# A change to a kernel

A Trainium2 kernel in Tile. Each change is traced through the code before it is run; then its result is given, and at the end why.

## The inputs

From the reference program:

~~~python
D_MODEL = 1024
BATCH = 1
SEQ = 512
DEPTH = 2
HEAD_DIM = 64
HGRN_WIDTH = D_MODEL // 4
HGRN_HEADS = HGRN_WIDTH // HEAD_DIM
HGRN_CHUNK = 64
FOURIER_WIDTH = D_MODEL // 4
FOURIER_GROUPS = FOURIER_WIDTH // HEAD_DIM
ATTN_WIDTH = D_MODEL // 2
ATTN_HEADS = ATTN_WIDTH // HEAD_DIM
MIX_WIDTH = HGRN_WIDTH + FOURIER_WIDTH + ATTN_WIDTH
DILATED_PATTERNS = ((128, 1), (512, 4), (2048, 16))
ROPE_THETA = 10000.0
D_FF = 4 * D_MODEL
RMS_EPS = 1e-6
NEG_BIG = -1e30
IN_SPLITS = (HGRN_WIDTH, HGRN_WIDTH, HGRN_WIDTH, HGRN_WIDTH, HGRN_WIDTH, FOURIER_WIDTH, ATTN_WIDTH, ATTN_WIDTH, ATTN_WIDTH)
IN_WIDTH = sum(IN_SPLITS)
SPLIT_POINTS = [sum(IN_SPLITS[:i + 1]) for i in range(len(IN_SPLITS) - 1)]
kernel_name = "hybrid_hgrn2_fnet_dilated_attn_encoder"
_drawn_inputs = setup_inputs
def setup_inputs(seed: int = 0) -> dict:
    key = jax.random.key(seed)
    ks = jax.random.split(key, 10)
    f32 = jnp.float32
    x = jax.random.normal(ks[0], (BATCH, SEQ, D_MODEL), f32)
    positions = jnp.broadcast_to(jnp.arange(SEQ, dtype=jnp.int32)[None, :], (BATCH, SEQ))
    attn_norm_w = 1.0 + 0.02 * jax.random.normal(ks[1], (DEPTH, D_MODEL), f32)
    w_in = jax.random.normal(ks[2], (DEPTH, D_MODEL, IN_WIDTH), f32) * D_MODEL ** -0.5
    hgrn_lower_bounds = 0.5 * jax.random.normal(ks[3], (DEPTH, 2, HGRN_WIDTH), f32)
    w_out = jax.random.normal(ks[4], (DEPTH, MIX_WIDTH, D_MODEL), f32) * MIX_WIDTH ** -0.5
    mlp_norm_w = 1.0 + 0.02 * jax.random.normal(ks[5], (DEPTH, D_MODEL), f32)
    w_up = jax.random.normal(ks[6], (DEPTH, D_MODEL, D_FF), f32) * D_MODEL ** -0.5
    w_down = jax.random.normal(ks[7], (DEPTH, D_FF, D_MODEL), f32) * D_FF ** -0.5
    final_norm_w = 1.0 + 0.02 * jax.random.normal(ks[8], (D_MODEL,), f32)
    return {"x": x, "positions": positions, "attn_norm_w": attn_norm_w, "w_in": w_in,
            "hgrn_lower_bounds": hgrn_lower_bounds, "w_out": w_out, "mlp_norm_w": mlp_norm_w,
            "w_up": w_up, "w_down": w_down, "final_norm_w": final_norm_w}
def setup_inputs(seed=0):
    import zlib
    import numpy as np
    out = dict(_drawn_inputs(seed))
    spreads = {}
    factors = {'attn_norm_w': 3.82, 'hgrn_lower_bounds': 5.764, 'final_norm_w': 2.994}
    for name, (base, spread) in spreads.items():
        noise = np.random.default_rng([zlib.crc32(name.encode()), seed]).standard_normal(out[name].shape)
        drawn = base * np.exp(spread * noise) if base else spread * noise
        out[name] = __import__('jax').numpy.asarray(drawn.astype(out[name].dtype))
    for name, factor in factors.items():
        out[name] = (out[name] * factor).astype(out[name].dtype)
    return out
~~~

## The kernel

This version passes the check below. Parts that the changes do not touch are left out, as marked.

~~~python
import math
from contextlib import ExitStack
import numpy as np
import concourse.bacc as bacc
import concourse.bass as bass
import concourse.tile as tile
from concourse import mybir
from concourse.bass_utils import run_bass_kernel_spmd
F32 = mybir.dt.float32
FR = mybir.dt.float32r
I32 = mybir.dt.int32
U8 = mybir.dt.uint8
AF = mybir.ActivationFunctionType
OP = mybir.AluOpType
PSUM = bass.MemoryType.PSUM
DRAM = bass.MemoryType.DRAM
D = 1024
S = 512
DEPTH = 2
DFF = 4096
P = 128
KT = D // P
EPS = 1e-6
NEG = -1e30
MAGIC = 12582912.0
NLEV = 5
COLD = 258
LN = (3.0, 3.5, 8.0)
LH = (5.0, 2.5, 2.0, 3.0, 1.0, 2.5)
LA = (5.0, 3.0, 0.8, 1.6)
LM = 2.0
HP = 400
DEEP = 2
START = "dqk{}1"
QUANT = 4
MANUAL = {mybir.EngineType.PE}
BUFS = {"gh": 9, "gm": 8, "ga": 10, "kl": 2, "th": 3, "tq": 3, "ta": 3, "rs": 6, "fss": 4, "ast": 3, "hw": 2,
        "wraw": 3, "wh": 2, "wl": 2, "xh": 1, "xl": 1, "rb": 1, "rr": 1, "pre": 2}
PBUFS = {"mm": 3, "sc": 2, "tr": 2, "pv": 1}
def _split12(a):
    a = np.asarray(a, np.float64)
    m, e = np.frexp(a)
    h = np.ldexp(np.rint(m * 4096.0), e - 12)
    l = (a - h).astype(np.float32).astype(np.float64)
    m, e = np.frexp(l)
    l = np.ldexp(np.rint(m * 4096.0), e - 12)
    return h.astype(np.float32), l.astype(np.float32)
def _constants():
    c = {}
    cf = np.zeros((P, 132), np.float32)
    cf[:, :128] = np.eye(P)
    cf[:, 128] = 1.0 / D
    cf[:64, 129] = 1.0 / 64
    cf[64:, 130] = 1.0 / 64
    inv = (10000.0 ** (-np.arange(0, 64, 2) / 64)).astype(np.float32)
    cf[:, 131] = np.tile(inv, 4)
    c["c_misc"] = cf
    u = np.arange(896)[None, :] - 384
    p = np.arange(P)[:, None]
    d = np.abs(u - p)
    cnt = (d <= 64).astype(int) + ((d % 4 == 0) & (d <= 256)) + (d % 16 == 0)
    lnc = np.full((P, 896), NEG, np.float32)
    lnc[cnt > 0] = np.log(cnt[cnt > 0].astype(np.float64)).astype(np.float32)
    c["c_lnc"] = lnc
    sel = np.zeros((P, 4, P), np.float32)
    for ch in range(4):
        for f in range(32):
            sel[32 * ch + f, ch, f::32] = 1.0
    c["c_sel"] = sel
    m = np.zeros((P, NLEV, 32), np.float32)
    s = (np.arange(P) % 32)[:, None]
    t = np.arange(32)[None, :]
    for lv in range(NLEV):
        b = 1 << lv
        m[:, lv] = (s // (2 * b) == t // (2 * b)) & (s // b != t // b)
    c["c_mask"] = m
    k = np.arange(64)
    ang = 2 * np.pi * (np.outer(k, k) % 64) / 64
    d1 = np.zeros((P, 2, P))
    for g in range(2):
        d1[64 * g:64 * g + 64, 0, 64 * g:64 * g + 64] = np.cos(ang) / 8.0
        d1[64 * g:64 * g + 64, 1, 64 * g:64 * g + 64] = np.sin(ang) / 8.0
    c["c_d1"] = np.stack(_split12(d1))
    tt = np.arange(S)
    sidx = np.arange(COLD)
    ang = 2 * np.pi * (np.outer(tt, sidx) % S) / S
    c2 = np.stack([np.cos(ang), np.sin(ang)]) / math.sqrt(S)
    c2 = c2.reshape(2, 4, P, COLD).transpose(0, 2, 1, 3)
    h, l = _split12(c2)
    c["c_d2"] = np.ascontiguousarray(np.stack([h[0], l[0], h[1], l[1]]).reshape(4, P, 4 * COLD))
    return c
def _inv2pi_parts():
    num = 159154943091895335768883763372514362034459645740456448747667344058896797634226535
    den = 10 ** len(str(num))
    out, tot = [], 0
    for sh in (14, 12, 12, 12, 12):
        num <<= sh
        q = num // den
        num -= q * den
        tot += sh
        out.append(float(q) * 2.0 ** (-tot))
    return out
class Trunk:
    def __init__(self, ctx, tc, t):
        self.tc, self.nc, self.t = tc, tc.nc, t
        pool = lambda name, bufs, **kw: ctx.enter_context(tc.tile_pool(name=name, bufs=bufs, **kw))
        self.cp = pool("cp", 1)
        self.ps = pool("ps", 1, space=PSUM)
        self.dr = pool("dr", 2, space=DRAM)
        self.clk = 0.0
        self.evt = {}
        self.wlist = self.weight_order()
        self.wnext = []
        self.fresh = []
        with tc.manual_schedule(engines=MANUAL):
            self.run()
    def mm(self, out, a, b, **kw):
        n = 1
        for d in out.shape[1:]:
            n *= d
        rate = 2400.0 if b.dtype == FR else 600.0 * 128.0 / max(32, out.shape[0])
        self.clk += max(n / rate, 0.026)
        self.nc.tensor.matmul(out, a, b, **kw)
    def tp(self, out, a, ident):
        self.clk += 0.107
        self.nc.tensor.transpose(out, a, ident)
    def weave(self, streams):
        live = [[g, 0.0] for g in streams]
        while live:
            while self.fresh:
                live.insert(0, [self.fresh.pop(), 0.0])
            times = [self.evt.get(w, 1e9) if isinstance(w, str) else w for _, w in live]
            i = next((i for i, w in enumerate(times) if w <= self.clk), None)
            if i is None:
                i = min(range(len(live)), key=lambda j: times[j])
                assert times[i] < 1e9, [w for _, w in live]
                self.clk = times[i]
            try:
                live[i][1] = next(live[i][0])
            except StopIteration:
                live.pop(i)
    def psum(self, tag, name):
        return self.ps.tile([P, 512], F32, tag=tag, name=name, bufs=PBUFS[tag])
    def buf(self, tag, shape, name, dt=F32):
        return self.cp.tile(shape, dt, tag=tag, name=name, bufs=BUFS[tag])
    def xk(self, k):
        return self.x[k // 2][:, k % 2, :]
    def setup(self):
        nc, cp, t = self.nc, self.cp, self.t
        self.one = cp.tile([P, 1], F32, name="one")
        nc.vector.memset(self.one, 1.0)
        self.preload(AF.Exp, self.one)
        self.nw = cp.tile([P, 2, DEPTH, KT], F32, name="nw")
        nc.sync.dma_start(self.nw, t["nw"])
        lbp = cp.tile([P, DEPTH, 4], F32, name="lbp")
        nc.sync.dma_start(lbp, t["lb"])
        self.lower_bounds(lbp)
        self.new_x("in")
        for k in range(KT):
            nc.sync.dma_start(self.xk(k), t["x"][:, k, :])
            if k == 0:
                self.prefetch()
        self.misc = cp.tile([P, 132], F32, name="misc")
        nc.sync.dma_start(self.misc, t["c_misc"])
        self.ident = self.misc[:, 0:128]
    def preload(self, func, src):
        nc = self.nc
        self.nc.scalar.activation(self.buf("pre", [P, 1], f"pre{len(self.wlist)}_{func.name}"), src, func)
    def setup_mixers(self):
        nc, cp, t = self.nc, self.cp, self.t
        self.lnc = cp.tile([P, 896], F32, name="lnc")
        self.mask = cp.tile([P, NLEV, 32], U8, name="mask")
        pos_i = self.buf("tq", [P, P], "pos_i", I32)
        for c in range(4):
            nc.sync.dma_start(pos_i[32 * c:32 * c + 32], t["pos"][c:c + 1, :].to_broadcast([32, P]))
        mf = self.buf("tq", [P, NLEV, 32], "mask_f")
        nc.sync.dma_start(mf, t["c_mask"])
        sel = self.buf("ga", [P, 4, P], "sel")
        nc.sync.dma_start(sel, t["c_sel"])
        nc.sync.dma_start(self.lnc, t["c_lnc"])
        nc.vector.tensor_copy(self.mask, mf)
        self.rope_args = (pos_i, sel)
    def new_x(self, name):
        self.x = [self.buf("gh", [P, 2, S], f"x_{name}{i}") for i in range(KT // 2)]
    def lower_bounds(self, lbp):
        nc, cp = self.nc, self.cp
        m = cp.tile([P, 4], F32, name="lbm")
        e = cp.tile([P, DEPTH, 4], F32, name="lbe")
        r = cp.tile([P, 4], F32, name="lbr")
        self.lb = cp.tile([P, DEPTH, 4], F32, name="lbv")
        self.oml = cp.tile([P, DEPTH, 4], F32, name="oml")
        nc.vector.tensor_tensor(m, lbp[:, 0], lbp[:, 1], op=OP.max)
        nc.vector.tensor_tensor(e, lbp, m[:, None, :].to_broadcast([P, DEPTH, 4]), op=OP.subtract)
        nc.scalar.activation(e, e, AF.Exp)
        nc.vector.tensor_tensor(r, e[:, 0], e[:, 1], op=OP.add)
        nc.vector.reciprocal(r, r)
        nc.vector.tensor_tensor(e, e, r[:, None, :].to_broadcast([P, DEPTH, 4]), op=OP.mult)
        nc.vector.tensor_tensor(self.lb[:, 0], e[:, 0], e[:, 0], op=OP.subtract)
        nc.vector.tensor_tensor(self.lb[:, 1], e[:, 0], e[:, 1], op=OP.add)
        nc.vector.tensor_tensor(self.lb[:, 1], self.lb[:, 1], e[:, 0], op=OP.subtract)
        nc.vector.tensor_scalar(self.oml, self.lb, -1.0, 1.0, op0=OP.mult, op1=OP.add)
    def rope_tables(self, pos_i, sel):
        nc, cp = self.nc, self.cp
        v = nc.vector
        tl = self.buf("ga", [P, 8, P], "rope_t")
        ang, acc, prod, rnd, a2 = (tl[:, i, :] for i in range(5))
        trig = tl[:, 5:7, :]
        a1 = self.buf("ga", [P, P], "rope_a1", FR)
        v.tensor_copy(ang, pos_i)
        v.tensor_scalar(ang, ang, self.misc[:, 131:132], None, op0=OP.mult)
        v.tensor_copy(a1, ang)
        a1 = a1.bitcast(F32)
        v.tensor_tensor(a2, ang, a1, op=OP.subtract)
        c = _inv2pi_parts()
        v.tensor_scalar(acc, a1, c[4], None, op0=OP.mult)
        for a, k in ((a2, 3), (a1, 3), (a2, 2)):
            v.scalar_tensor_tensor(acc, a, c[k], acc, op0=OP.mult, op1=OP.add)
        for a, k in ((a1, 2), (a2, 1), (a1, 1), (a2, 0), (a1, 0)):
            v.tensor_scalar(prod, a, c[k], None, op0=OP.mult)
            v.tensor_scalar(rnd, prod, MAGIC, MAGIC, op0=OP.add, op1=OP.subtract)
            v.tensor_tensor(prod, prod, rnd, op=OP.subtract)
            v.tensor_tensor(acc, acc, prod, op=OP.add)
        rope = self.buf("ga", [P, 2, S], "rope")
        self.rope = self.dr.tile([P, 2, S], F32, tag="drope", name="drope", bufs=1)
        for i, off in enumerate((0.25, 0.0)):
            if off:
                v.tensor_scalar(prod, acc, off, None, op0=OP.add)
            else:
                v.tensor_copy(prod, acc)
            for _ in range(2):
                v.tensor_scalar(rnd, prod, MAGIC, MAGIC, op0=OP.add, op1=OP.subtract)
                v.tensor_tensor(prod, prod, rnd, op=OP.subtract)
            tr = trig[:, i, :]
            nc.scalar.activation(tr, prod, AF.Sin, scale=2.0 * math.pi)
            ps = self.psum("tr", f"rope_ps{i}")
            for ch in range(4):
                self.mm(ps[:, ch * P:(ch + 1) * P], sel[:, ch, :], tr, start=True, stop=True)
            nc.scalar.activation(rope[:, i, :], ps, AF.Copy)
        nc.scalar.dma_start(self.rope, rope)
    def weight_order(self):
        w, o = self.t, []
        for l in range(DEPTH):
            for i in (4, 0, 1, 5, 2, 3, 6, 7, 8, 9, 10, 11, 12, 13, 18, 19, 14, 15, 16, 17, 20, 21, 22, 23):
                o.append((w["w_in"][l, i], f"in{l}_{i}"))
            for i in range(2):
                o.append((i, f"fc{l}_{i}"))
            for m in range(KT):
                o.append((w["w_out"][l, m], f"wo{l}_{m}"))
            for hf in range(2):
                for f in range(16):
                    o.append((w["w_up"][l, 16 * hf + f], f"up{l}_{16 * hf + f}"))
                if l < DEPTH - 1:
                    for m in range(KT):
                        for c in range(2):
                            o.append((w["w_dn"][hf, m, c], f"dn{l}_{hf}{m}{c}"))
                else:
                    for q in range(4):
                        for c in range(4):
                            o.append((w["w_dt"][hf, q, c], f"dt{l}_{hf}{q}{c}"))
        return o
    def prefetch(self):
        nc = self.nc
        if not self.wlist:
            return
        src, name = self.wlist.pop(0)
        h = self.buf("wh", [P, 1032], f"wh_{name}", FR)
        l = self.buf("wl", [P, 1032], f"wl_{name}", FR)
        if isinstance(src, int):
            nc.gpsimd.dma_start(h, self.t["c_d2"][2 * src])
            nc.gpsimd.dma_start(l, self.t["c_d2"][2 * src + 1])
        else:
            raw = self.buf("wraw", [P, 1024], f"wr_{name}")
            nc.sync.dma_start(raw, src)
            nc.scalar.activation(h[:, :1024], raw, AF.Copy)
            nc.vector.tensor_tensor(l[:, :1024], raw, h[:, :1024].bitcast(F32), op=OP.subtract)
        self.wnext.append((name, h, l))
    def weights(self, name, ahead=True):
        if not self.wnext:
            self.prefetch()
        n, h, l = self.wnext.pop(0)
        assert n == name, (n, name)
        if ahead and not self.wnext:
            self.prefetch()
        return h, l
    def mac3(self, out, triples, start, stop, by_tile=False):
        if by_tile:
            for i, tr in enumerate(triples):
                yield from self.mac3(out, [tr], start and i == 0, stop and i == len(triples) - 1)
                yield 0.0
            return
        seq = [(ah, bh) for ah, al, bh, bl in triples]
        seq += [(ah, bl) for ah, al, bh, bl in triples]
        seq += [(al, bh) for ah, al, bh, bl in triples]
        for i, (a, b) in enumerate(seq):
            self.mm(out, a, b, start=start and i == 0, stop=stop and i == len(seq) - 1, skip_group_check=True)
            if i % QUANT == QUANT - 1:
                yield 0.0
    def rsqrt_small(self, ps, n, name):
        nc = self.nc
        v = nc.vector
        m = self.buf("rs", [P, 8], f"m_{name}")[:, :n]
        s = self.buf("rs", [P, 8], f"s_{name}")[:, :n]
        y = self.buf("rs", [P, 8], f"y_{name}")[:, :n]
        v.tensor_scalar(m, ps, EPS, None, op0=OP.add)
        nc.scalar.activation(s, m, AF.Sqrt)
        v.reciprocal(y, s)
        v.tensor_tensor(s, y, y, op=OP.mult)
        v.tensor_tensor(s, s, m, op=OP.mult)
        v.tensor_scalar(s, s, -0.5, 1.5, op0=OP.mult, op1=OP.add)
        v.tensor_tensor(y, y, s, op=OP.mult)
        return y
    def norm_operands(self, which, layer):
        nc = self.nc
        xh = self.buf("xh", [P, KT, S], f"xh{which}{layer}", FR)
        xl = self.buf("xl", [P, KT, S], f"xl{which}{layer}", FR)
        acc = self.buf("th", [P, S], f"nacc{which}{layer}")
        for k in range(KT):
# ... lines 318 to 336 left out
        ps = self.psum("tr", f"nps{which}{layer}")
# ... lines 338 to 352 left out
    def proj_T(self, name, by_tile=False, tag="mm"):
        h, l = self.weights(name)
        ps = self.psum(tag, f"mm_{name}")
        yield from self.mac3(ps, [(h[:, k * P:(k + 1) * P], l[:, k * P:(k + 1) * P], self.xh[:, k, :], self.xl[:, k, :])
                                  for k in range(KT)], True, True, by_tile)
        return ps
    def proj_tok(self, names, name, xh, xl, evac, tags=("mm", "mm")):
        n = len(tags)
        ps = [self.psum(tag, f"mt_{name}{i}") for i, tag in enumerate(tags)]
# ... lines 362 to 371 left out
    def hgrn_proj(self, layer, p):
        nc = self.nc
        v = nc.vector
        tags = (("mm", "mm", "mm"), ("sc", "sc", "pv"))[p]
        zq = yield from self.proj_T(f"in{layer}_{4 + p}", p == 0, tags[0])
        zz = []
        self.fresh.append(self.hgrn_gates(layer, p, zq, zz))
        for j in range(2):
            zz.append((yield from self.proj_T(f"in{layer}_{2 * p + j}", False, tags[1 + j])))
        self.evt[f"zp{layer}{p}"] = self.clk
# ... lines 382 to 415 left out
    def hgrn_pad(self, lv, k):
        for lo in (0, 64):
            half = lambda z: z[lo:lo + 64].rearrange("p j s -> p (j s)").rearrange("p (n e b) -> p n e b", e=2, b=1 << lv)[:, :, lo // 64, :]
            self.nc.scalar.activation(half(self.kp[lv]), half(k), AF.Copy)
    def hgrn_values(self, layer):
        nc = self.nc
        self.hv = self.buf("gm", [P, 4, 256], f"hv{layer}")
        self.gs = self.buf("gm", [P, 2, S], f"gs{layer}")
        def ev(it, ps):
            nc.scalar.activation(self.hv[:, it, :], ps, AF.Copy, scale=self.rcol[:, it:it + 1])
        yield from self.proj_tok([f"in{layer}_6", f"in{layer}_7"], f"hi{layer}",
                                 lambda k: self.xh[:, k, :], lambda k: self.xl[:, k, :], ev)
        self.evt[f"hv{layer}"] = self.clk + 1.0
    def hgrn_gate(self, layer, p):
        nc = self.nc
        v = nc.vector
        zg = yield from self.proj_T(f"in{layer}_{8 + p}")
        gn = self.buf("th", [P, S], f"hgn{layer}{p}")
        v.tensor_tensor(gn, zg, self.rb, op=OP.mult)
        sg = self.buf("th", [P, S], f"hgs{layer}{p}")
        nc.scalar.activation(sg, gn, AF.Sigmoid)
        v.tensor_tensor(self.gs[:, p, :], gn, sg, op=OP.mult)
        self.evt[f"hg{layer}{p}"] = self.clk + 1.0
    def hgrn_levels(self, layer, p):
# ... lines 440 to 448 left out
        def groups(ps, kk, qq):
            for j in range(2):
                for it in range(4):
                    for g in range(4):
                        c0 = it * P + g * 32
                        cc = j * 128 + it * 32
                        mm(ps[32 * g:32 * g + 32, cc:cc + 32], kk[:, j, c0:c0 + 32], qq[:, j, c0:c0 + 32],
                           start=True, stop=True, skip_group_check=True)
        ps = self.psum(tag, f"hd{layer}{p}")
# ... lines 458 to 460 left out
        at = f.rearrange("p j (a b) -> p j a b", b=P)
# ... lines 462 to 472 left out
                            c0 = it * P + 64 * w
                            cs = slice(c0, c0 + 64)
                            mm(hb[j][64 * w:64 * w + 32, cs], k[0:64, j, c0:c0 + 32], q[0:64, j, cs], start=True, stop=True, skip_group_check=True)
                            mm(hb[j][64 * w + 32:64 * w + 64, cs], k[64:128, j, c0 + 32:c0 + 64], q[64:128, j, cs], start=True, stop=True, skip_group_check=True)
            else:
                for j in range(2):
                    for it in range(4):
                        c0, c1, c2 = it * P, it * P + 64, it * P + 128
                        mm(hb[j][0:64, c1:c2], k[0:64, j, c0:c1], q[0:64, j, c1:c2], start=True, stop=True, skip_group_check=True)
                        mm(hb[j][64:128, c0:c1], k[64:128, j, c1:c2], q[64:128, j, c0:c1], start=True, stop=True, skip_group_check=True)
                for j in range(2):
                    nc.scalar.activation(at[:, j].rearrange("p a b -> p (a b)"), hb[j], AF.Copy)
            nb = S // blk
            te = tot.rearrange("p (n e) -> p n e", e=2)
            if lv > 0:
                new = tots[:, toff:toff + 2 * nb]
                v.tensor_tensor(new, te[:, :, 0], te[:, :, 1], op=OP.mult)
                toff += 2 * nb
                tot = new
                te = tot.rearrange("p (n e) -> p n e", e=2)
            with self.tc.high_priority(offset=HP):
                for z, odd, lo in ((k, 0, 0), (k, 1, 64), (q, 1, 0), (q, 0, 64)):
                    zv = z[lo:lo + 64].rearrange("p j s -> p (j s)").rearrange("p (n e b) -> p n e b", e=2, b=blk)
                    dst = zv[:, :, odd, :]
                    v.tensor_tensor(dst, dst, te[lo:lo + 64, :, 1 - odd, None].to_broadcast([64, nb, blk]), op=OP.mult)
                    if z is k and lo == 64 and lv + 1 < NLEV:
                        self.hgrn_pad(lv + 1, k)
            if lv < NLEV:
                v.copy_predicated(wt.rearrange("p a b c -> p (a b) c"), self.mask[:, lv, None, :].to_broadcast([P, 8, 32]),
                                  ps[:, 0:256].rearrange("p (a c) -> p a c", c=32))
            blk *= 2
            yield self.clk + LH[1]
        af = at.rearrange("p j a b -> p (j a) b")
        for g in range(4):
            gs = slice(32 * g, 32 * g + 32)
            v.tensor_copy(af[gs, :, gs], wt[gs].rearrange("p j a b -> p (j a) b"))
        te = tot.rearrange("p (n e) -> p n e", e=2)
        new = tots[:, toff:toff + 8]
        v.tensor_tensor(new, te[:, :, 0], te[:, :, 1], op=OP.mult)
        new = new.rearrange("p (j a) -> p j a", j=2)
        kt = self.buf("gh", [P, 2, 4, P], f"hkt{layer}{p}")
        st = self.buf("ta", [P, 2, 4, 64], f"hst{layer}{p}")
        nc.gpsimd.memset(st[0:64, :, 0, :], 0.0)
        nc.gpsimd.memset(st[64:128, :, 3, :], 0.0)
        for j in range(2):
            ps = self.psum(tag, f"hk{layer}{p}{j}")
            for a in range(4):
                self.tp(ps[:, a * P:(a + 1) * P], k[:, j, a * P:(a + 1) * P], self.ident)
            nc.scalar.activation(kt[:, j].rearrange("p a b -> p (a b)"), ps, AF.Copy)
        yield self.clk + LH[2]
        yield f"hv{layer}"
        ps = self.psum(("tr", "sc")[p], f"hs{layer}{p}")
        pss = ps.rearrange("p (j a c) -> p j a c", j=2, a=4)
        for j in range(2):
            h = 2 * p + j
            for a in range(3):
                for dr in range(2):
                    lo = 64 * dr
                    mm(pss[lo:lo + 64, j, a + dr, :], kt[:, j, a + dr, lo:lo + 64], self.hv[:, a + dr, 64 * h:64 * h + 64],
                       start=True, stop=True, skip_group_check=True)
        v.tensor_copy(st[0:64, :, 1, :], pss[0:64, :, 0, :])
        v.tensor_copy(st[64:128, :, 2, :], pss[64:128, :, 3, :])
        for j in range(2):
            for a in (1, 2):
                v.scalar_tensor_tensor(st[0:64, j, a + 1, :], st[0:64, j, a, :], new[0:64, j, a:a + 1], pss[0:64, j, a, :],
                                       op0=OP.mult, op1=OP.add)
                b = 3 - a
                v.scalar_tensor_tensor(st[64:128, j, b - 1, :], st[64:128, j, b, :], new[64:128, j, b:b + 1], pss[64:128, j, b, :],
                                       op0=OP.mult, op1=OP.add)
        yield self.clk + LH[3]
        po = self.psum("pv", f"ho{layer}{p}")
        for it in range(4):
            ss = slice(it * P, (it + 1) * P)
            for j in range(2):
                h = 2 * p + j
                mm(po[64 * j:64 * j + 64, ss], self.hv[:, it, 64 * h:64 * h + 64], at[:, j, it, :],
                   start=it == 0, stop=False, skip_group_check=True)
            for j in range(2):
                mm(po[64 * j:64 * j + 64, ss], st[:, j, it, :], q[:, j, ss], start=False, stop=it == 3, skip_group_check=True)
        sq = self.buf("ta", [P, S], f"hsq{layer}{p}")
        nc.scalar.activation(sq, po, AF.Square)
        yield self.clk + LH[4]
        pn = self.psum(("tr", "sc")[p], f"hn{layer}{p}")
        for it in range(4):
            mm(pn[:, 2 * it:2 * it + 2], sq[:, it * P:(it + 1) * P], self.misc[:, 129:131], start=True, stop=True)
        r = self.rsqrt_small(pn[:, 0:8], 8, f"h{layer}{p}")
        yield self.clk + LH[5]
        yield f"hg{layer}{p}"
        pb = self.psum(("tr", "sc")[p], f"hbc{layer}{p}")
        for it in range(4):
            for j in range(2):
                mm(pb[64 * j:64 * j + 64, it * P:(it + 1) * P], r[:, 2 * it + j:2 * it + j + 1].to_broadcast([P, 64]), self.ident,
                   start=True, stop=True, skip_group_check=True)
        rg = self.buf("ta", [P, S], f"hrg{layer}{p}")
        v.tensor_tensor(rg, self.gs[:, p, :], pb, op=OP.mult)
        og = self.buf("ta", [P, S], f"hog{layer}{p}")
        v.tensor_tensor(og, rg, po, op=OP.mult)
        self.mix_in(layer, p, og)
        self.evt[f"ho{layer}{p}"] = self.clk
    def mix_in(self, layer, k, val):
        m = self.buf("gm", [P, 2, S], f"mix{layer}{k}", FR)
        self.nc.scalar.activation(m[:, 0, :], val, AF.Copy)
        self.nc.vector.tensor_tensor(m[:, 1, :], val, m[:, 0, :].bitcast(F32), op=OP.subtract)
        self.mix[k] = m
        self.evt[f"mix{layer}{k}"] = self.clk + LM
    def rope_scale(self, layer):
        nc = self.nc
        self.rr = self.buf("rr", [P, 2, S], f"rr{layer}")
        nc.scalar.dma_start(self.rr, self.rope)
        for i in range(2):
            nc.gpsimd.tensor_tensor(self.rr[:, i, :], self.rr[:, i, :], self.rb, op=OP.mult)
    def attn_qk(self, layer, g, which):
        nc = self.nc
        v = nc.vector
        base = 10 + 4 * g + 2 * which
        p1 = yield from self.proj_T(f"in{layer}_{base}")
        p2 = yield from self.proj_T(f"in{layer}_{base + 1}")
        cos, sin = self.rr[:, 0, :], self.rr[:, 1, :]
        sc = 0.125 if which == 0 else 1.0
        hh = self.buf("ga", [P, 2, S], f"qkh{which}{layer}{g}", FR)
        ll = self.buf("ga", [P, 2, S], f"qkl{which}{layer}{g}", FR)
        dd = self.dr.tile([4, 192, S], F32, tag=f"d{which}", name=f"d{which}{layer}{g}")
        dl = self.dr.tile([4, 64, S], F32, tag="dl", name=f"dl{layer}{g}") if which else None
        for i, (a, b, op) in enumerate(((p1, p2, OP.subtract), (p2, p1, OP.add))):
            ta = self.buf("tq", [P, S], f"ra{which}{layer}{g}{i}")
            tb = self.buf("tq", [P, S], f"rb{which}{layer}{g}{i}")
            v.tensor_tensor(ta, a, cos, op=OP.mult)
            v.tensor_tensor(tb, b, sin, op=OP.mult)
            v.tensor_tensor(ta, ta, tb, op=op)
            nc.scalar.activation(hh[:, i, :], ta, AF.Copy, scale=sc)
            v.scalar_tensor_tensor(ll[:, i, :], ta, sc, hh[:, i, :].bitcast(F32), op0=OP.mult, op1=OP.subtract)
        hs, ls = (b.bitcast(F32).rearrange("p i t -> p (i t)") for b in (hh, ll))
        row = lambda d, a: d[:, a:a + 64, :].rearrange("h (r i) t -> h r (i t)", i=2)
        for a, b in (((64, hs), (128, ls), (0, ls)) if which == 0 else ((0, hs), (64, hs))):
            nc.sync.dma_start(row(dd, a), b)
        if which:
            nc.sync.dma_start(row(dl, 0), ls)
        return dd, dl
    def attn_proj(self, layer, g):
        nc = self.nc
        dq = yield from self.attn_qk(layer, g, 0)
        dk = yield from self.attn_qk(layer, g, 1)
        self.dqk[g] = (dq[0], dk[0], dk[1])
        self.evt[f"dqk{layer}{g}"] = self.clk + 4.0
        va = self.buf("ga", [P, 4, 256], f"va{layer}{g}")
        def ev(it, ps):
            nc.scalar.activation(va[:, it, :], ps, AF.Copy, scale=self.rcol[:, it:it + 1])
        yield from self.proj_tok([f"in{layer}_{18 + 2 * g}", f"in{layer}_{19 + 2 * g}"], f"cv{layer}{g}",
                                 lambda k: self.xh[:, k, :], lambda k: self.xl[:, k, :], ev)
        self.va[g] = va
        self.evt[f"va{layer}{g}"] = self.clk + 1.0
    def attn_load(self, layer, g, pr):
        nc = self.nc
        if pr:
            yield f"qk{layer}{g}0"
        yield f"dqk{layer}{g}"
        hs = slice(2 * pr, 2 * pr + 2)
        qs = self.buf("ga", [P, 2, S], f"qs{layer}{g}{pr}", FR)
        ks = self.buf("ga", [P, 2, S], f"ks{layer}{g}{pr}", FR)
        kl = self.buf("kl", [P, S], f"kl{layer}{g}{pr}", FR)
        dq, dk, dl = self.dqk[g]
        dq2 = dq[hs].rearrange("a r t -> (a r) t")
        nc.gpsimd.dma_start(qs, bass.AP(tensor=dq2.tensor, offset=dq2.offset + 64 * S, ap=[[S, P], [P * S, 2], [1, S]]))
        nc.gpsimd.dma_start(ks, dk[hs, 0:P, :].rearrange("a r t -> r a t"))
        nc.gpsimd.dma_start(kl, dl[hs].rearrange("a r t -> (a r) t"))
        self.qk[g, pr] = (qs, ks, kl)
        self.evt[f"qk{layer}{g}{pr}"] = max(self.clk, self.evt[f"dqk{layer}{g}"]) + LA[0]
    def attn_heads(self, layer):
        nc = self.nc
        v, mm = nc.vector, self.mm
        tiles = [(g, pr, it, j) for g in range(2) for pr in range(2) for it in range(4) for j in range(2)]
        n = len(tiles)
        sc_t, ready, pts, po = {}, {}, {}, {}
        def score(i):
            g, pr, it, j = tiles[i]
            qs, ks, kl = self.qk[g, pr]
            ss = slice(it * P, (it + 1) * P)
            nm = f"{layer}{g}{pr}{j}{it}"
            lo = slice(64 * j, 64 * j + 64)
            sc = self.psum("sc", f"sc{nm}")
            mm(sc, qs[:, j, ss], ks[:, j, :], start=True, stop=False)
            mm(sc, qs[lo, j, ss], kl[lo], start=False, stop=True)
            tt = self.buf("ta", [P, S], f"at{nm}")
            st4 = self.buf("ast", [P, 4], f"ast{nm}")
            v.tensor_tensor_reduce(tt, sc, self.lnc[:, 384 - it * P:384 - it * P + S], 1.0, -3e38, OP.add, OP.max, st4[:, 0:1])
            v.tensor_scalar(st4[:, 1:2], st4[:, 0:1], -1.0, None, op0=OP.mult)
            nc.scalar.activation(tt, tt, AF.Exp, bias=st4[:, 1:2], accum_out=st4[:, 2:3])
            v.reciprocal(st4[:, 3:4], st4[:, 2:3])
            v.tensor_scalar(tt, tt, st4[:, 3:4], None, op0=OP.mult)
            sc_t[i] = tt
            ready[i] = self.clk + LA[1]
        def turn(i):
            g, pr, it, j = tiles[i]
            if j == 0:
                pts[i // 2] = self.buf("ga", [P, 2, 4, P], f"pt{layer}{g}{pr}{it}")
            pt, tt = pts[i // 2], sc_t.pop(i)
            tr = self.psum("tr", f"at_tr{layer}{g}{pr}{j}{it}")
            for jt in range(4):
                self.tp(tr[:, jt * P:(jt + 1) * P], tt[:, jt * P:(jt + 1) * P], self.ident)
            nc.scalar.activation(pt[:, j], tr.rearrange("p (a b) -> p a b", b=P), AF.Copy)
            ready["t", i] = self.clk + LA[2]
        def value(i):
            g, pr, it, _ = tiles[i]
            ss = slice(it * P, (it + 1) * P)
            if it == 0:
                po[g, pr] = self.psum("pv", f"ao{layer}{g}{pr}")
            o, pt, va = po[g, pr], pts.pop(i // 2), self.va[g]
            for jt in range(4):
                for j in range(2):
                    hh = 2 * pr + j
                    mm(o[64 * j:64 * j + 64, ss], va[:, jt, 64 * hh:64 * hh + 64], pt[:, j, jt, :],
                       start=it == 0 and jt == 0, stop=jt == 3, skip_group_check=True)
            if it == 3:
                self.mix_in(layer, 4 + 2 * g + pr, o)
                ready["p"] = self.clk + LA[3]
        never = 1e9
        si = ti = vi = 0
        while vi < n // 2:
# ... lines 691 to 698 left out
            if si < n and si - ti < DEEP and (si // 2 - vi) < 3:
                g, pr, it, j = tiles[si]
                w = 0.0
                if it == 0 and j == 0:
                    w = max(self.evt.get(f"{e}", never) for e in (f"qk{layer}{g}{pr}", f"va{layer}{g}", START.format(layer)))
                if w < never:
                    pick.append((w, 0))
            if not pick:
                yield f"qk{layer}{g}{pr}"
                yield f"va{layer}{g}"
                yield START.format(layer)
                continue
            now = [c for w, c in pick if w <= self.clk]
# ... lines 712 to 723 left out
                score(si)
                si += 1
                if it == 3 and j == 1:
                    self.evt[f"ah{layer}{g}{pr}"] = self.clk
                    if g == 0:
                        self.fresh.append(self.attn_load(layer, 1, pr))
            yield 0.0
    def fourier(self, layer):
        nc, t = self.nc, self.t
        v = nc.vector
        us = []
        d1 = self.buf("tq", [P, 2, 256], f"d1{layer}", FR)
        nc.gpsimd.dma_start(d1, t["c_d1"].rearrange("h p a b -> p h (a b)"))
        for p in range(2):
            pu = yield from self.proj_T(f"in{layer}_{22 + p}")
            u = self.buf("gh", [P, 2, S], f"fu{layer}{p}", FR)
            nc.scalar.activation(u[:, 0, :], pu, AF.Copy)
            v.tensor_tensor(u[:, 1, :], pu, u[:, 0, :].bitcast(F32), op=OP.subtract)
            us.append(u)
        yield self.clk + 1.5
        ab = []
        for it in range(4):
            ps = self.psum("mm", f"f1{layer}{it}")
            ss = slice(it * P, (it + 1) * P)
            for p in range(2):
                yield from self.mac3(ps[:, p * 256:(p + 1) * 256], [(us[p][:, 0, ss], us[p][:, 1, ss], d1[:, 0, :], d1[:, 1, :])], p == 0, True)
            tm = self.buf("th", [P, S], f"ft{layer}{it}")
            nc.scalar.activation(tm, ps, AF.Copy, scale=self.rcol[:, it:it + 1])
            a = self.buf("gh", [P, 2, 2, 256], f"fab{layer}{it}", FR)
            nc.scalar.activation(a[:, 0].rearrange("p a b -> p (a b)"), tm, AF.Copy)
            v.tensor_tensor(a[:, 1].rearrange("p a b -> p (a b)"), tm, a[:, 0].rearrange("p a b -> p (a b)").bitcast(F32), op=OP.subtract)
            ab.append(a)
            yield 0.0
        yield self.clk + 2.5
        pq = [[None, None], [None, None]]
        for i in range(2):
            ch, cl = self.weights(f"fc{layer}_{i}")
            for p in range(2):
                ps = self.psum("mm", f"f2{layer}{p}{i}")
                yield from self.mac3(ps[:, 0:COLD], [(ab[it][:, 0, p, i * P:(i + 1) * P], ab[it][:, 1, p, i * P:(i + 1) * P],
                                                     ch[:, it * COLD:(it + 1) * COLD], cl[:, it * COLD:(it + 1) * COLD]) for it in range(4)], True, True)
                pq[p][i] = ps
                if i == 1:
                    qq = self.buf("th", [P, S], f"fq{layer}{p}")
                    nc.scalar.activation(qq[:, 0:257], pq[p][1][:, 0:257], AF.Copy)
                    yy = self.buf("th", [P, S], f"fy{layer}{p}")
                    v.tensor_tensor(yy[:, 0:257], pq[p][0][:, 0:257], qq[:, 0:257], op=OP.subtract)
                    v.tensor_tensor(yy[:, 511:256:-1], pq[p][0][:, 1:256], qq[:, 1:256], op=OP.add)
                    self.mix_in(layer, 2 + p, yy)
                    yield self.clk + (1.5 if p == 0 else 0.0)
    def side(self, layer):
        yield f"ho{layer}0"
        yield f"ho{layer}1"
        self.fresh.append(self.attn_load(layer, 0, 0))
        self.fresh.append(self.attn_load(layer, 0, 1))
        yield from self.attn_heads(layer)
    def main(self, layer):
        nc = self.nc
        self.mix = [None] * 8
        self.dqk, self.qk, self.va = {}, {}, {}
        self.kp = [self.buf("ga", [P, 2, S], f"kp{layer}{lv}") for lv in range(NLEV)]
        for lv in range(NLEV):
            nc.gpsimd.memset(self.kp[lv], 0.0)
        self.norm_operands(0, layer)
        self.fresh.append(self.norm_stats(0, layer))
        if layer == 0:
            self.setup_mixers()
        yield from self.hgrn_proj(layer, 0)
        yield from self.hgrn_proj(layer, 1)
        yield from self.hgrn_values(layer)
        yield from self.hgrn_gate(layer, 0)
        yield from self.hgrn_gate(layer, 1)
        if layer == 0:
            with self.tc.issue_after(self.late.ins):
                self.rope_tables(*self.rope_args)
        self.rope_scale(layer)
        yield from self.attn_proj(layer, 0)
        yield from self.attn_proj(layer, 1)
        yield from self.fourier(layer)
        yield from self.out_proj(layer)
        yield from self.mlp(layer)
    def out_mac(self, ps, h, l, ks):
        return self.mac3(ps, [(h[:, k * P:(k + 1) * P], l[:, k * P:(k + 1) * P], self.mix[k][:, 0, :], self.mix[k][:, 1, :])
                              for k in ks], 0 in ks, KT - 1 in ks)
    def out_proj(self, layer):
        nc = self.nc
        src = self.t["x"] if layer == 0 else self.spill
        self.new_x(f"a{layer}")
        part = []
        for m in range(KT):
            if m == 0:
                for i in range(2):
                    h, l = self.weights(f"wo{layer}_{i}", i == 0)
                    ps = self.psum("mm", f"mo{layer}{i}")
                    yield from self.out_mac(ps, h, l, (0, 1, 2, 3, 4, 5))
                    part.append((h, l, ps))
                for k in (6, 7):
                    yield f"mix{layer}{k}"
                    yield from self.out_mac(part[0][2], *part[0][:2], (k,))
                self.prefetch()
                ps = part[0][2]
            elif m == 1:
                h, l, ps = part[1]
                yield from self.out_mac(ps, h, l, (6, 7))
            else:
                h, l = self.weights(f"wo{layer}_{m}")
                ps = self.psum("mm", f"mo{layer}{m}")
                yield from self.out_mac(ps, h, l, range(KT))
            xo = self.buf("tq", [P, S], f"xo{layer}{m}")
            nc.sync.dma_start(xo, src[:, m, :])
            nc.vector.tensor_tensor(self.xk(m), xo, ps, op=OP.add)
    def mlp_act(self, layer, f, ps):
        nc = self.nc
        r = self.buf("ta", [P, S], f"mr{layer}{f}")
        nc.vector.scalar_tensor_tensor(r, ps, 0.0, self.rb, op0=OP.max, op1=OP.mult)
        a = self.buf("ga" if f % 16 < 10 else "gm", [P, 2, S], f"ma{layer}{f}", FR)
        nc.scalar.activation(r, r, AF.Square)
        nc.scalar.activation(a[:, 0, :], r, AF.Copy)
        nc.vector.tensor_tensor(a[:, 1, :], r, a[:, 0, :].bitcast(F32), op=OP.subtract)
        return a
    def mlp(self, layer):
        nc = self.nc
        last = layer == DEPTH - 1
        self.norm_operands(1, layer)
        self.fresh.append(self.norm_stats(1, layer))
        if last:
            self.xt = [self.buf("gh", [P, D], f"xtok{it}") for it in range(4)]
            self.fresh.append(self.x_tok())
        for half in range(2):
            a, ps = [], []
            for f in range(16):
                ps.append((yield from self.proj_T(f"up{layer}_{half * 16 + f}", half == 0 and f == 0)))
                if half == 0 and f < 2:
                    continue
                yield f"rb1{layer}"
                while ps:
                    a.append(self.mlp_act(layer, half * 16 + len(a), ps.pop(0)))
            if last:
                if half == 0:
                    yield "xtok"
                if half == 1:
                    fw = self.buf("gm", [P, D], "fw")
                    nc.sync.dma_start(fw, self.t["fw"].to_broadcast([P, D]))
                    xo = [self.buf("gm", [P, D], f"fo{it}") for it in range(4)]
                    ss = [self.buf("fss", [P, 8], f"fss{it}") for it in range(4)]
                for q in range(4):
                    def ev(it, ps, q=q):
                        cs = slice(q * 256, (q + 1) * 256)
                        d = self.xt[it][:, cs]
                        nc.vector.tensor_tensor(d, d, ps, op=OP.add)
                        if half == 1:
                            st = ss[it]
                            o = xo[it][:, cs]
                            nc.scalar.activation(o, d, AF.Square, accum_out=st[:, q:q + 1])
                            if q == 3:
                                r = self.final_scale(it, st)
                            nc.vector.tensor_tensor(o, d, fw[:, cs], op=OP.mult)
                            if 0 < q < 3:
                                nc.vector.tensor_tensor(st[:, q:q + 1], st[:, q:q + 1], st[:, q - 1:q], op=OP.add)
                            if q == 3:
                                nc.scalar.activation(xo[it][:, 0:512], xo[it][:, 0:512], AF.Copy, scale=r)
                                nc.sync.dma_start(self.t["out"][it * P:(it + 1) * P, 0:512], xo[it][:, 0:512])
                                nc.vector.tensor_scalar(xo[it][:, 512:], xo[it][:, 512:], r, None, op0=OP.mult)
                                nc.sync.dma_start(self.t["out"][it * P:(it + 1) * P, 512:], xo[it][:, 512:])
# ... lines 888 to 898 left out
    def x_tok(self):
        nc = self.nc
        yield self.clk + 20.0
        for it in range(4):
            for hf in range(2):
                ps = self.psum("tr", f"xt{it}{hf}")
                for k in range(4):
                    self.tp(ps[:, k * P:(k + 1) * P], self.xk(4 * hf + k)[:, it * P:(it + 1) * P], self.ident)
                nc.vector.tensor_copy(self.xt[it][:, hf * 512:(hf + 1) * 512], ps)
                yield self.clk + 4.0
        self.evt["xtok"] = self.clk
    def final_scale(self, it, st):
        v = self.nc.vector
        m, s, y, e = (st[:, i:i + 1] for i in (4, 5, 6, 7))
        v.tensor_tensor(s, st[:, 2:3], st[:, 3:4], op=OP.add)
        v.tensor_scalar(m, s, 1.0 / D, EPS, op0=OP.mult, op1=OP.add)
        self.nc.scalar.activation(s, m, AF.Sqrt)
        v.reciprocal(y, s)
        v.tensor_tensor(e, y, y, op=OP.mult)
        v.tensor_tensor(e, e, m, op=OP.mult)
        v.tensor_scalar(e, e, -0.5, 1.5, op0=OP.mult, op1=OP.add)
        v.tensor_tensor(y, y, e, op=OP.mult)
        return y
    def run(self):
        self.setup()
        for layer in range(DEPTH):
            self.weave([self.hgrn_levels(layer, 0), self.hgrn_levels(layer, 1), self.side(layer), self.main(layer)])
            if layer + 1 < DEPTH:
                self.spill = self.dr.tile([P, KT, S], F32, tag="spill", name=f"spill{layer}", bufs=1)
                for k in range(KT // 2):
                    self.nc.gpsimd.dma_start(self.spill[:, 2 * k:2 * k + 2, :], self.x[k])
# ... lines 930 to 939 left out
    def chunk_T(w, cols):
        k = w.shape[0] // P
        return w[:, cols].reshape(k, P, len(cols)).transpose(1, 0, 2).reshape(P, -1)
    def chunk_tok(w, cols, k0):
        return chunk_T(w[k0 * P:(k0 + 4) * P], cols)
# ... lines 945 to 981 left out
def build(arrays):
    nc = bacc.Bacc("TRN2", target_bir_lowering=False, num_devices=1)
    t = {}
    for name, a in arrays.items():
        t[name] = nc.dram_tensor(f"in_{name}", a.shape, mybir.dt.from_np(a.dtype), kind="ExternalInput").ap()
    t["out"] = nc.dram_tensor("out_0", (S, D), F32, kind="ExternalOutput").ap()
    with tile.TileContext(nc) as tc:
        with ExitStack() as ctx:
            Trunk(ctx, tc, t)
    return nc
def kernel(**inputs):
    arrays = _layout(**inputs)
    nc = build(arrays)
    r = run_bass_kernel_spmd(nc, [{f"in_{k}": v for k, v in arrays.items()}], core_ids=[0])
    return np.asarray(r.results[0]["out_0"]).reshape(1, S, D)
~~~

## The check

Each version is built for the chip and then run in the instruction-level simulator with its race detector on. The run must end, and the outputs must be finite and agree with the reference within bounds. A version can fail by a data race, a semaphore race, a deadlock, NaN or inf, wrong values, a read of memory that it has not written, or a refusal by the build. The simulator fills memory that was never written with NaN and refuses most reads of bytes that still belong to an earlier tile. Tile gives a tile its slot at its first write; tiles of one tag take their slots in the order in which the code first writes them, while other ready work may be reordered; a deadlock over slots is found when the kernel is built.

## Change 1, to the kernel above

~~~diff
--- before.py
+++ after.py
@@ -31,7 +31,7 @@
 LM = 2.0
 HP = 400
 DEEP = 2
-START = "dqk{}1"
+START = "ho{}1"
 QUANT = 4
 MANUAL = {mybir.EngineType.PE}
 BUFS = {"gh": 9, "gm": 8, "ga": 10, "kl": 2, "th": 3, "tq": 3, "ta": 3, "rs": 6, "fss": 4, "ast": 3, "hw": 2,
@@ -175,7 +175,7 @@
             nc.sync.dma_start(pos_i[32 * c:32 * c + 32], t["pos"][c:c + 1, :].to_broadcast([32, P]))
         mf = self.buf("tq", [P, NLEV, 32], "mask_f")
         nc.sync.dma_start(mf, t["c_mask"])
-        sel = self.buf("ga", [P, 4, P], "sel")
+        sel = self.buf("gm", [P, 4, P], "sel")
         nc.sync.dma_start(sel, t["c_sel"])
         nc.sync.dma_start(self.lnc, t["c_lnc"])
         nc.vector.tensor_copy(self.mask, mf)
@@ -202,10 +202,10 @@
     def rope_tables(self, pos_i, sel):
         nc, cp = self.nc, self.cp
         v = nc.vector
-        tl = self.buf("ga", [P, 8, P], "rope_t")
+        tl = self.buf("gm", [P, 8, P], "rope_t")
         ang, acc, prod, rnd, a2 = (tl[:, i, :] for i in range(5))
         trig = tl[:, 5:7, :]
-        a1 = self.buf("ga", [P, P], "rope_a1", FR)
+        a1 = self.buf("gm", [P, P], "rope_a1", FR)
         v.tensor_copy(ang, pos_i)
         v.tensor_scalar(ang, ang, self.misc[:, 131:132], None, op0=OP.mult)
         v.tensor_copy(a1, ang)
@@ -220,7 +220,7 @@
             v.tensor_scalar(rnd, prod, MAGIC, MAGIC, op0=OP.add, op1=OP.subtract)
             v.tensor_tensor(prod, prod, rnd, op=OP.subtract)
             v.tensor_tensor(acc, acc, prod, op=OP.add)
-        rope = self.buf("ga", [P, 2, S], "rope")
+        rope = self.buf("gm", [P, 2, S], "rope")
         self.rope = self.dr.tile([P, 2, S], F32, tag="drope", name="drope", bufs=1)
         for i, off in enumerate((0.25, 0.0)):
             if off:
@@ -240,7 +240,7 @@
     def weight_order(self):
         w, o = self.t, []
         for l in range(DEPTH):
-            for i in (4, 0, 1, 5, 2, 3, 6, 7, 8, 9, 10, 11, 12, 13, 18, 19, 14, 15, 16, 17, 20, 21, 22, 23):
+            for i in (4, 0, 1, 5, 2, 3, 6, 7, 8, 9, 18, 19, 20, 21, 10, 11, 12, 13, 14, 15, 16, 17, 22, 23):
                 o.append((w["w_in"][l, i], f"in{l}_{i}"))
             for i in range(2):
                 o.append((i, f"fc{l}_{i}"))
@@ -540,6 +540,8 @@
                 v.scalar_tensor_tensor(st[64:128, j, b - 1, :], st[64:128, j, b, :], new[64:128, j, b:b + 1], pss[64:128, j, b, :],
                                        op0=OP.mult, op1=OP.add)
         yield self.clk + LH[3]
+        if p:
+            yield f"ho{layer}0"
         po = self.psum("pv", f"ho{layer}{p}")
         for it in range(4):
             ss = slice(it * P, (it + 1) * P)
@@ -609,11 +611,12 @@
             nc.sync.dma_start(row(dl, 0), ls)
         return dd, dl
     def attn_proj(self, layer, g):
-        nc = self.nc
         dq = yield from self.attn_qk(layer, g, 0)
         dk = yield from self.attn_qk(layer, g, 1)
         self.dqk[g] = (dq[0], dk[0], dk[1])
         self.evt[f"dqk{layer}{g}"] = self.clk + 4.0
+    def attn_values(self, layer, g):
+        nc = self.nc
         va = self.buf("ga", [P, 4, 256], f"va{layer}{g}")
         def ev(it, ps):
             nc.scalar.activation(va[:, it, :], ps, AF.Copy, scale=self.rcol[:, it:it + 1])
@@ -793,6 +796,8 @@
         yield from self.hgrn_values(layer)
         yield from self.hgrn_gate(layer, 0)
         yield from self.hgrn_gate(layer, 1)
+        yield from self.attn_values(layer, 0)
+        yield from self.attn_values(layer, 1)
         if layer == 0:
             with self.tc.issue_after(self.late.ins):
                 self.rope_tables(*self.rope_args)
~~~

### Trace

1. The diff, hunk by hunk.
- `START` goes from `"dqk{}1"` to `"ho{}1"`: the event that gates the first score of each (g, pr) in `attn_heads`.
- `sel`, `rope_t`, `rope_a1`, `rope` move from tag "ga" (10 slots) to "gm" (8 slots).
- `weight_order`: 18, 19, 20, 21 move ahead of 10..17.
- `hgrn_levels`: p=1 yields `ho{layer}0` before `po = self.psum("pv", ...)` (1 slot).
- `attn_proj` is split; `va` ("ga") and its `proj_tok` form `attn_values`.
- `main` calls `attn_values` for g=0, 1 after `hgrn_gate(layer, 1)`.

2. Does `assert n == name` hold? `main` now asks 4,0,1; 5,2,3; 6,7; 8; 9; then `18 + 2 * g`, `19 + 2 * g` = 18,19,20,21; then `base = 10 + 4 * g + 2 * which` = 10..13, 14..17; then 22,23. That equals the new list.

3. Sizes. `sel` is 4·128·4 = 2048 B, `rope_t` 4096 B, `rope_a1` 512 B, `rope` 4096 B per partition. A "gm" slot is already 4096 B (`hv`, `gs`, `mix`), and "ga" keeps 4096 B through `hh`. No growth.

4. "gm" slots, layer 0. Write order of printed tiles: sel(1), hv(2), gs(3), then mix0 and mix1 somewhere around rope_t, rope_a1, rope. That is 8 tiles for 8 slots, so none needs a release. The three tiles `rope_t`, `rope_a1` and `rope` depend on `pos_i`, `sel`, `misc`, a "tr" bank and `issue_after(self.late.ins)`; `self.late` is set in lines left out. The rope tiles die at `nc.scalar.dma_start(self.rope, rope)`, and hv, gs die at `og` of p=1, before any score. Six slots return, and mix2..mix7 are six tiles. Layer 1 has only hv, gs, mix0..7 as before. No cycle on this tag, provided hidden lines add no "gm" tile.

5. Who writes `va` before its reader? `ev` writes `va[:, it, :]` with `scale=self.rcol[:, it:it + 1]`; `hgrn_values` already reads `rcol` the same way earlier in `main`, so the name is bound by then. `value(i)` reads `self.va[g]`, and the first score is gated on `va{layer}{g}`, set at the end of `attn_values`. Closed by that gate.

6. The new yield. `ho{layer}0` is set by the last line of `hgrn_levels(layer, 0)`, which needs `hv` and `hg{layer}0`, both from `main` without blocking. No cycle in `weave`. "pv" order: the p=1 projection bank, ho0, ho1, ao…; ho0's last reader `og` is traced before ho1's first matmul. This only removes a hazard.

7. What does `START` now allow? `side` already yields `ho0`, `ho1` before `attn_heads`, so START is always met. The gate becomes `qk{layer}00` and `va{layer}0`. Scores of g=0 may interleave on TensorE, whose order is fixed by `manual_schedule`, with projections 14..17. `evt["dqk0"] = clk + 4.0`, `qk00 = max(clk, dqk0) + 5.0`, and `attn_load(0,1)` yields `qk00` first, so `qk01` is 5 later again. One `proj_T` is 24 matmuls × 512/2400 = 5.1. With T the end of projection 13: loads of pair 0 traced at T+4, scores from T+9, loads of pair 1 at T+9. Projections 14, 15 take 10.2 of their own clock, so hh/ll of q(g=1) are written after about T+10.2 and those of k(g=1) after T+20.5 plus interleaved scores.

8. Can `attn_load(layer, 1, pr)` read `self.dqk[1]` early? It yields `dqk{layer}1` first; `weave` treats an unset event as 1e9 and picks `main`, which does not block until `mix6`. Closed. If g=0 finishes before `qk10` exists, `pick` is empty and the stream yields. The DRAM tiles d0, d1, dl serve g=0, 1 as before.

9. "ga" slots, 10, printed tiles only. kp0..4 (5), va0, va1 make 7; hh, ll of q(g=0) 9; hh of k(g=0) 10. ll of k needs a release: the q pair is freed by its three `nc.sync.dma_start(row(dd, a), b)`, independent of later TensorE work. The kp tiles die in the levels; their readers are partly left out but precede `ho1`. If a hidden "ga" tile exists in `hgrn_gates` or `hgrn_levels`, va0/va1 take slots earlier than before; against that, `sel` has left the tag during that phase, and rope_t, rope_a1, rope (3 more, written near the same point) left too. The old peak there was kp 5 + sel + 3 = 9, then hh; the new is 5 + 2 = 7, then hh. Pressure in layer 0 falls. In layer 1 it rises by two until kp dies: 5 + 2 + 2 = 9, and the k pair waits only on DMAs of the q pair.

10. "ga" during attention, kp free (loads start only after `ho1`). Live: va0, va1, qs/ks 00, qs/ks 01 = 6. `pts` tiles: `(si // 2 - vi) < 3` bounds them to 3, giving 9. hh of g=1 makes 10, ll needs an 11th. Can that block for ever? With `DEEP = 2`, ll waits for a pt release by `value` matmuls. Trip by trip: pt0 is written at turn(0), read at value(0), which needs turn(1). A third pt (index vi+2) is written at turn(2vi+4); whether value(vi) is traced earlier depends on the pick lines left out. Worst case: three pts live, then hh, ll traced. ll's VectorE write waits on value(vi), whose inputs pt[vi] and va are complete and traced before; its matmuls come later in TensorE order, behind projection or score matmuls. A projection needs an "mm" bank: p1, p2 are freed by the `tensor_tensor` into ta/tb; i=1 needs "tq" slots, 3: ta0, tb0, ta1, and tb1 takes tb0's slot, freed after the subtract. So both banks are released without ll. Later scores need "sc" and "ta" slots freed by VectorE work independent of ll; VectorE is not in MANUAL, so ready work may pass it. Weight splits into "wl" likewise do not depend on ll. value(vi) runs, the slot frees. A fourth pt comes only after value(vi).

11. g=1 loads. `attn_load(1,0)` follows the last score of pair 00, which frees qs/ks 00 and kl00 ("kl" 2 slots); `attn_load(1,1)` follows pair 01 likewise. hh/ll of k(g=1) precede them and free by DMA. "kl" order 00, 01, 10, 11 is kept.

12. "tr" banks. `rope_ps` is traced before attention and evacuated into `rope`, which has a slot by step 4. `rope_scale` reads `self.rope` after its writer, unchanged. No operand, engine or index expression is altered.

13. Lines left out: the pick loop, `hgrn_gates`, the head of `hgrn_levels`, `proj_tok`, `norm_stats`.

14. Weighing. The data flow is unchanged and the weight order matches. The one possible fault is a slot deadlock on "ga" when ll of g=1 is the 11th tile; it is bounded by `(si // 2 - vi) < 3` and released by `value` matmuls that do not depend on it. The forecast is a pass, with a build deadlock the residual risk.

Verdict before the run: it passes the check (chance of passing: 62 in 100).

### Result

The version passed the check.

## Why change 1 passed

A near version deadlocked:

~~~text
DeadlockException: Deadlock detected!
Tile wh_in0_8_1471 (needed by I-1475, InstActivation from kernel.py::274) is waiting for a slot of tag 'wh' of pool 'cp' (bufs=2); all of that tag's slots are held by wh_in0_20_1270, wh_in0_21_1375.
Tile wr_in0_11_1695 (needed by I-1696, InstDMACopy from kernel.py::273) is waiting for a slot of tag 'wraw' of pool 'cp' (bufs=3); all of that tag's slots are held by wr_in0_10_1582, wr_in0_8_1473, wr_in0_9_1546.
Tile ho01_1444 (needed by I-1445, InstMatmult from kernel.py::123) is waiting for a slot of tag 'pv' of pool 'ps' (bufs=1); all of that tag's slots are held by ho00_1185.
[cut]
~~~

From that version to this one:

~~~diff
--- before.py
+++ after.py
@@ -241,5 +241,5 @@
         w, o = self.t, []
         for l in range(DEPTH):
-            for i in (4, 0, 1, 5, 2, 3, 6, 7, 18, 19, 20, 21, 8, 9, 10, 11, 12, 13, 14, 15, 16, 17, 22, 23):
+            for i in (4, 0, 1, 5, 2, 3, 6, 7, 8, 9, 18, 19, 20, 21, 10, 11, 12, 13, 14, 15, 16, 17, 22, 23):
                 o.append((w["w_in"][l, i], f"in{l}_{i}"))
             for i in range(2):
@@ -541,4 +541,6 @@
                                        op0=OP.mult, op1=OP.add)
         yield self.clk + LH[3]
+        if p:
+            yield f"ho{layer}0"
         po = self.psum("pv", f"ho{layer}{p}")
         for it in range(4):
@@ -793,8 +795,8 @@
         yield from self.hgrn_proj(layer, 1)
         yield from self.hgrn_values(layer)
+        yield from self.hgrn_gate(layer, 0)
+        yield from self.hgrn_gate(layer, 1)
         yield from self.attn_values(layer, 0)
         yield from self.attn_values(layer, 1)
-        yield from self.hgrn_gate(layer, 0)
-        yield from self.hgrn_gate(layer, 1)
         if layer == 0:
             with self.tc.issue_after(self.late.ins):
~~~

The weak point is the single "pv" bank (`"pv": 1`) under a fixed TensorE order (`MANUAL`). `po` of p=0 is released by `og = rg * po`. `rg` needs `self.gs[:, p, :]` from projection `in0_8`, and `pb`, both TensorE work. The rule comes from the code and the message: a matmul waiting for a slot must not stand in TensorE order ahead of the matmuls that free that slot.

The near version ran `attn_values` before `hgrn_gate`. The ids give the trace order: ho00_1185, wh_in0_21_1375, ho01_1444, wh_in0_8_1471. I-1445 waits for "pv", held by ho00_1185. Its release needs `in0_8`, whose matmuls come after I-1445. `wh_in0_8` also waits on `wh_in0_20` and `wh_in0_21`, whose remaining readers likely sit behind I-1445 too; the message is cut. The "wraw" wait follows from that. Tile found the cycle while building, so no program resulted.

This version puts the gates and weights 8, 9 ahead of 18 to 21, and adds ``if p: yield f"ho{layer}0"``. That event is set after `og` of p=0 is traced, so ho01's first matmul follows `in0_8` and `pb`. The original kernel had no such yield; only the `weave` clock, with the gates directly after `hgrn_values`, kept that order. Either fix alone: not run. The chip: not run.

The trace in hindsight. Step 6 decided it: `og` of p=0 is traced before ho1's first matmul. It did not tie this to TensorE order, and step 14 ranked "ga" as the main risk, while the near deadlock was on "pv".

Step 4 has three false statements. "The rope tiles die at `nc.scalar.dma_start(self.rope, rope)`": only `rope` does; `sel` and `rope_t` are last read by the `rope_ps` matmuls, and `rope_a1` earlier, by VectorE. "hv, gs die at `og` of p=1": `hv` is last read by the `po` matmuls, `gs` by `rg`. "Layer 1 has only hv, gs, mix0..7": "gm" also holds 12 `ma` tiles (6 per half), `fw` and 4 `fo`, all unchanged by the diff. Step 10 has one false statement: the "ta" slots of the scores are not freed by VectorE work; `tt` is last read by the TensorE transposes in `turn`.

Steps 4, 9 and 10 rested on left-out lines (`self.late`, the `kp` readers, the pick loop). The build settles those slot doubts: no cycle on "ga" or "gm".

To carry over. When work is reordered in a kernel whose TensorE order is fixed by hand, take each one-slot PSUM tag and check that every matmul feeding the holder's last reader is traced before the next tile's first matmul. Check also whether an event enforces that order or only the estimated clock does.
